# A change to a kernel

A Trainium2 kernel in raw Bass. Each change is traced through the code before it is run; then its result is given, and at the end why.

## The inputs

From the reference program:

~~~python
D_MODEL = 2048
BATCH = 1
SEQ = 256
DEPTH = 2
N_A_LAYERS = max(DEPTH // 2, 1)
N_B_LAYERS = DEPTH - N_A_LAYERS
SSM_EXPAND = 2
D_INNER = SSM_EXPAND * D_MODEL
SSM_HEAD_DIM = 64
SSM_HEADS = D_INNER // SSM_HEAD_DIM
SSM_GROUPS = 8
D_STATE = 128
D_CONV = 4
CHUNK = 128
GN = SSM_GROUPS * D_STATE
CONV_DIM = D_INNER + 2 * GN
D_IN_PROJ = D_INNER + CONV_DIM + SSM_HEADS
ATT_HEAD_DIM = 64
ATT_HEADS = D_MODEL // ATT_HEAD_DIM
KV_HEADS = 4
Q_PER_KV = ATT_HEADS // KV_HEADS
Q_WIDTH = ATT_HEADS * ATT_HEAD_DIM
KV_WIDTH = KV_HEADS * ATT_HEAD_DIM
WINDOW = 128
ROT_DIM = ATT_HEAD_DIM // 4
ROPE_THETA = 500000.0
ALPHA = (2.0 * DEPTH) ** 0.25
BETA = (8.0 * DEPTH) ** -0.25
EPS = 1e-5
DEPTH_2 = 1
N_MIXERS = 2
GRID_W = 64
NA_HEADS = 16
NA_HEAD_DIM = D_MODEL // NA_HEADS
WIN_H = 8
WIN_W = 16
ML_PROJ_FACTOR = 2
ML_INNER = ML_PROJ_FACTOR * D_MODEL
ML_HEADS = 4
ML_HEAD_DIM = ML_INNER // ML_HEADS
ML_QKV_BLOCK = 4
ML_CONV_K = 4
ML_CHUNK = 64
MLP_HIDDEN = 4 * D_MODEL
def setup_inputs(seed=0):
    out = dict(first_inputs(seed))
    for name, value in second_inputs(seed + 1).items():
        if name != "x":
            out[name + "_2"] = value
    return out
def setup_inputs(seed=0):
    import zlib
    import numpy as np
    out = dict(_drawn_inputs(seed))
    spreads = {}
    factors = {'a_conv_b': 5.252,
     'a_norm_w': 7.383,
     'kv_b': 8.0,
     'b_q_bias': 8.0,
     'b_sinks': 8.0,
     'norm_mix_2': 7.775,
     'norm_mlp_2': 9.415,
     'na_q_gain_2': 8.0,
     'na_k_gain_2': 8.0,
     'na_rel_bias_2': 2.903}
    for name, (base, spread) in spreads.items():
        noise = np.random.default_rng([zlib.crc32(name.encode()), seed]).standard_normal(out[name].shape)
        drawn = base * np.exp(spread * noise) if base else spread * noise
        out[name] = __import__('jax').numpy.asarray(drawn.astype(out[name].dtype))
    for name, factor in factors.items():
        out[name] = (out[name] * factor).astype(out[name].dtype)
    return out
~~~

## The kernel

This version passes the check below. Parts that the changes do not touch are left out, as marked.

~~~python
from contextlib import ExitStack
import numpy as np
import concourse.bass as bass
from concourse import mybir
F32 = mybir.dt.float32
F32R = mybir.dt.float32r
I32 = mybir.dt.int32
ALU = mybir.AluOpType
ACT = mybir.ActivationFunctionType
AX_X = mybir.AxisListType.X
P = 128
T = 256
TT = T // P
D = 2048
KT = D // P
PANEL = 512
LINE = 4 * PANEL
NB = PANEL // P
# ... lines 19 to 24 stand in the diff
SSM_HEADS = INNER // HD
GROUPS = 8
HPG = SSM_HEADS // GROUPS
PAIRS = HPG // 2
CONV_DIM = INNER + 2 * GROUPS * P
CONV_TILES = CONV_DIM // P
XS_TILES = INNER // P
B_TILE0, C_TILE0 = XS_TILES, XS_TILES + GROUPS
# ... lines 33 to 44 left out
AH = D // HD
KVH = 4
QPK = AH // KVH
GATE_UNITS = D // PANEL * UPP
AP = AH // 2
# ... lines 50 to 65 left out
NH = 16
ND = D // NH
GW = 64
ROWS = T // GW
WW, WH = 16, 8
NA_SCALE = ND ** -0.5
BW = 2 * WW - 1
PADW = 2 * GW
DIAGS = 2 * ROWS - 1
KEPT_DIAGS = DIAGS - 1
HIDDEN = 4 * D
NV_UNITS = D // PANEL * UPP
# ... lines 78 to 93 left out
HEADS_KEPT, ROOTS = 4, 4
# ... lines 95 to 103 left out
class Steps:
    def __init__(self, sem):
        self.sem, self.n, self.dyn = sem, 0, 0
    def done(self, ins):
        ins.then_inc(self.sem, 1)
        self.n += 1
        return self.n + self.dyn
    def wait(self, eng, value):
        eng.wait_ge(self.sem, value)
# ... lines 113 to 121 left out
def program(nc, xT, x, pos, conv_w, conv_b, dt_bias, a_log, d_skip, norm_w, w_in, w_out, kv_w, kv_b, b_in,
# ... lines 123 to 125 left out
    with es:
        sems = {}
        def S(name):
            if name not in sems:
                sems[name] = es.enter_context(nc.semaphore(name))
            return sems[name]
        cursor = [16512]
        def place(name, shape, dt=F32, at=None):
            size = 4 * int(np.prod(shape[1:]))
            size = (size + 31) // 32 * 32
            if at is None:
                at = cursor[0]
                cursor[0] += size
            assert at + size <= 229344, (name, at, size)
            return nc.alloc_sbuf_tensor_at(name, list(shape), dt, offset=at)
        def align(to):
            cursor[0] = (cursor[0] + to - 1) // to * to
        ident = place("ident", [P, P])
        ones = place("ones", [P, 1])
        nhalf = place("nhalf", [P, TT * NH])
        g2col = place("g2col", [P, KT])
        b2col = place("b2col", [P, KT])
# ... lines 148 to 150 left out
        whi = place("whi", [P, RING, 2, PANEL], F32R)
        wlo = place("wlo", [P, RING, 2, PANEL], F32R)
        xhl = place("xhl", [P, KT, 2, T], F32R)
        xh, xl = xhl[:, :, 0, :], xhl[:, :, 1, :]
        mask = place("mask", [P, 3 * P])
        mask01 = place("mask01", [P, 3 * P])
        gcol = place("gcol", [P, 2, KT])
        bcol = place("bcol", [P, 2, KT])
        rcol = place("rcol", [P, 2, KT])
        stats = place("stats", [P, TT, 4, 6])
# ... lines 161 to 166 stand in the diff
        snk = place("snk", [P, AH])
        nsnk = place("nsnk", [P, AH])
        qg = place("qg", [P, 1])
        kg = place("kg", [P, 1])
        halfpi = place("halfpi", [P, 1])
        ssq = place("ssq", [P, TT])
        rsq = place("rsq", [P, TT])
        rx = place("rx", [P, TT])
# ... lines 175 to 177 left out
        xtok = place("xtok", [P, TT, D])
# ... lines 179 to 189 left out
        xin = place("xin", [P, KT, T], at=yh_at)
# ... lines 191 to 208 left out
        wdt = place("wdt", [P, KT, SSM_HEADS], at=a0)
        wdr = place("wdr", [P, KT, 2 * SSM_HEADS], F32R, at=a0 + 4096)
        dv = {}
        for n, name in enumerate(["dlo", "v", "nab", "dt", "da", "cum", "one"]):
# ... lines 213 to 215 left out
        qt = place("qt", [P, TT, D])
        gT = place("gT", [P, KT, T])
        kvt = place("kvt", [P, TT, PANEL])
        kd = place("kd", [P, TT, KVH, 2, HD])
        oT = place("oT", [P, KT, T])
# ... lines 221 to 229 left out
        xtmp = place("xtmp", [P, 2, 2, T])
# ... lines 231 to 235 left out
        bias = place("bias", [P, NH, KEPT_DIAGS * GW])
# ... lines 237 to 260 left out
        ps = es.enter_context(nc.psum_tensor("ps", [P, 8, PANEL], F32))
        bias_dram = nc.dram_tensor("bias_scratch", [DIAGS * NH, GW, PADW], F32, kind="Internal").ap()
        cum_dram = nc.dram_tensor("cum_scratch", [SSM_HEADS, T], F32, kind="Internal").ap()
# ... lines 264 to 271 left out
        def load_unit(sp, u, dyn, src):
            if u >= RING:
                sp.wait_ge(S("lo_ready"), u + 1 - RING + dyn * 8)
            sp.dma_start(raw[:, u % RING], src).then_inc(S(f"landed{u % RING}"), 16)
        def split_hi(act, u, dyn):
            act.wait_ge(S(f"landed{u % RING}"), 16 * (u // RING + 1) + dyn * (16 * 8 // RING))
            if u >= RING:
                act.wait_ge(S("unit_done"), u + 1 - RING + dyn * 8)
            act.activation(whi[:, u % RING], raw[:, u % RING], ACT.Copy).then_inc(S("hi_ready"), 1)
        def split_lo(dve, u, dyn):
            dve.wait_ge(S("hi_ready"), u + 1 + dyn * 8)
            dve.tensor_tensor(wlo[:, u % RING], raw[:, u % RING], whi[:, u % RING].bitcast(F32),
                              ALU.subtract).then_inc(S("lo_ready"), 1)
        def feature_unit(pe, u, dyn, c, bank, ah, al):
            pe.wait_ge(S("lo_ready"), u + 1 + dyn * 8)
# ... lines 287 to 295 left out
            last.then_inc(S("unit_done"), 1)
        def wide_unit(pe, u, dyn, c, bank):
            pe.wait_ge(S("lo_ready"), u + 1 + dyn * 8)
# ... lines 299 to 309 left out
            last.then_inc(S("unit_done"), 1)
        def token_unit(pe, u, dyn, c, bank, ah, al, kts, halves=None):
            pe.wait_ge(S("lo_ready"), u + 1 + dyn * 8)
            for t in range(2):
                if halves:
                    pe.wait_ge(S(halves[t][0]), halves[t][1])
                k = 2 * c + t
                for m in range(TT):
                    o = ps[:, bank + m, :]
                    x_h = ah[:, k, m * P:(m + 1) * P]
                    x_l = al[:, k, m * P:(m + 1) * P]
                    pe.matmul(o, x_h, whi[:, u % RING, t, :], start=(k == 0), stop=False)
                    pe.matmul(o, x_h, wlo[:, u % RING, t, :], start=False, stop=False)
                    last = pe.matmul(o, x_l, whi[:, u % RING, t, :], start=False, stop=(k == kts - 1))
            last.then_inc(S("unit_done"), 1)
        def token_tail(pe, u, c, bank, ah, al, kts, dyn=0):
            pe.wait_ge(S("lo_ready"), u + TAIL + dyn * 8)
            for m in range(TT):
                o = ps[:, bank + m, :]
                for e in range(TAIL):
                    for t in range(2):
                        k = 2 * (c + e) + t
                        x_h = ah[:, k, m * P:(m + 1) * P]
# ... lines 333 to 336 left out
                    if m == TT - 1:
                        last.then_inc(S("unit_done"), 1)
                if m == 0:
                    last.then_inc(S("first_rows_done"), 1)
        XBC, Z, OUT, KV, Q, GATE = (UNIT0[n] for n in ("xbc", "z", "out", "kv", "q", "gate"))
        WO, NQ, NK, NV, NO, MLP = (UNIT0[n] for n in ("wo", "nq", "nk", "nv", "no", "mlp"))
        END = UNITS
        L_KV, L_Q, L_GATE, L_WO, L_NQ, L_NK, L_NV, L_NO, L_MLP = 0, 1, 5, 9, 13, 17, 21, 25, 29
# ... lines 345 to 347 left out
        def wait(eng, name, value):
            if not isinstance(value, int) or value > 0:
                eng.wait_ge(S(name), value)
# ... lines 351 to 356 left out
        def small_loads(eng, sem):
            def load(some):
                for dst, src in some:
                    eng.dma_start(dst, src).then_inc(S(sem), 16)
# ... lines 361 to 366 left out
        def _(sp):
# ... lines 368 to 378 left out
            def decay_rows(half):
                if half > 1:
                    sp.wait_ge(S("diff_ready"), 2 * (half - 1))
                src = cum_dram[half * HPG // 2:(half + 1) * HPG // 2, :].rearrange("h t -> (h t)")
# ... lines 383 to 408 left out
            with sp.Fori(0, QUARTERS) as q:
# ... lines 410 to 412 left out
                with sp.Fori(0, 4) as i:
                    for c in range(UPP):
                        rows = w2[bass.ds(q * D + c * 2 * P, 2 * P), bass.ds(i * PANEL, PANEL)]
                        load_unit(sp, MLP + 4 * UPP + c, q * 8 + i, rows.rearrange("(t p) n -> p t n", p=P))
            for i in range(3):
                sp.wait_ge(S("x4_ready"), i + 1)
                sp.dma_start(out[:, i * PANEL:(i + 1) * PANEL].rearrange("(m p) n -> p m n", p=P),
                             xtok[:, :, i * PANEL:(i + 1) * PANEL]).then_inc(S("stored"), 16)
            sp.wait_ge(S("x4_rows"), 1)
            sp.dma_start(out[0:P, 3 * PANEL:], xtok[:, 0, 3 * PANEL:]).then_inc(S("stored"), 16)
# ... lines 423 to 427 left out
        def _(pool):
# ... lines 429 to 439 left out
            pool.affine_select(out=ident[:], in_=ident[:], compare_op=ALU.not_equal, fill=1.0, base=0,
# ... lines 441 to 467 left out
            for n in range(DIAGS):
                pool.wait_ge(S("unit_done"), UPP * (BC_PANELS + n))
                rows = slice(n * NH, (n + 1) * NH)
                pool.dma_start(bias_dram[rows], padrow[rows].unsqueeze(1).to_broadcast([NH, GW, PADW]))\
                    .then_inc(S("pad_out"), 16)
            def group_sums(i):
                pool.wait_ge(S("sq_ready"), i + 1)
                pool.tensor_tensor(zs[:, 0:2, :].rearrange("p a b -> p (a b)"), zs[:, 0:2, :].rearrange("p a b -> p (a b)"),
                                   zs[:, 2:4, :].rearrange("p a b -> p (a b)"), ALU.add).then_inc(S("sq_half"), 1)
                pool.wait_ge(S("sq_half"), i + 1)
                pool.tensor_tensor(zs[:, 0, :], zs[:, 0, :], zs[:, 1, :], ALU.add).then_inc(S("sq_summed"), 1)
            def group_rstd(i):
                pool.wait_ge(S("ms_read"), i + 1)
                pool.tensor_tensor(rs2[:], ms2[:], nhalf[:, 0:TT], ALU.pow).then_inc(S("rs_ready"), 1)
            for i in range(GROUPS):
                group_sums(i)
                group_rstd(i)
            pool.wait_ge(S("ms_read"), GROUPS)
            for m in range(TT):
                pool.dma_start(xtok[:, m, :], x[m * P:(m + 1) * P, :]).then_inc(S("xtok_in"), 16)
# ... lines 488 to 493 stand in the diff
                        .then_inc(S("rstd_ready"), 1)
            def rms_rstd(n):
                pool.wait_ge(S("ssq_ready"), n + 1)
                v = g.done(pool.tensor_scalar(var[:], ssq[:], 1.0 / D, RMS_EPS, ALU.mult, ALU.add))
                g.wait(pool, v)
                if n == 0:
                    v = g.done(pool.tensor_tensor(rx[:], var[:], nhalf[:, 0:TT], ALU.pow))
                    g.wait(pool, v)
# ... lines 502 to 509 left out
            pool.wait_ge(S("unit_done"), KV)
            pool.dma_start(kvbias[:], kv_b.rearrange("(a n) -> a n", a=1).to_broadcast([P, PANEL]))\
                .then_inc(S("kvb_in"), 16)
            def norm_rows(layer, first, every, sem):
                for n in range(NORM_PIECES):
                    pool.wait_ge(S("unit_done"), first + every * n)
                    at = n // 2 * PANEL
                    src = (ln_g, ln_b)[n % 2]
                    pool.dma_start(lnrow[:, n % 2, at:at + PANEL],
                                   src[layer:layer + 1, at:at + PANEL].to_broadcast([P, PANEL])).then_inc(S(f"{sem}{n // 2}"), 16)
            for n in range(D // PANEL):
                pool.wait_ge(S("unit_done"), KV + 4 + 2 * n)
                src = q_bias[n * PANEL:(n + 1) * PANEL].rearrange("(a n) -> a n", a=1)
                pool.dma_start(qbias[:, n * PANEL:(n + 1) * PANEL], src.to_broadcast([P, PANEL]))\
# ... lines 524 to 527 left out
            def neighbour_bias(half, n):
                src = bass.AP(bias_dram.tensor, (n + 1 - half) * NH * GW * PADW + GW - 1,
                              [[PADW - 1, GW], [GW * PADW, NH], [1, GW]])
                pool.dma_start(bias[half * GW:(half + 1) * GW, :, n * GW:(n + 1) * GW], src)\
                    .then_inc(S(f"bias_in{half}"), 16)
            def columns_kept(half, first):
                pool.wait_ge(S("nrs_ready" if half else "rx_ready"), 1)
                pool.wait_ge(S(f"bias_in{half}"), 16 * KEPT_DIAGS)
                for n in range(NH // HEADS_KEPT):
                    v = bias[half * GW:(half + 1) * GW, n * HEADS_KEPT:(n + 1) * HEADS_KEPT]\
                        .rearrange("p h (i c) -> p (h i) c", c=GW)
                    rows = HEADS_KEPT * KEPT_DIAGS
                    pool.wait_ge(S("unit_done"), first + 2 * n)
                    lo = v[:, :, 0:GW - WW]
                    a = g.done(pool.affine_select(out=lo, in_=lo, compare_op=ALU.is_ge, fill=NEG, base=WW // 2,
                                                  pattern=[[0, rows], [1, GW - WW]], channel_multiplier=-1))
                    pool.wait_ge(S("unit_done"), first + 2 * n + 1)
                    g.wait(pool, a)
                    hi = v[:, :, WW:]
                    g.done(pool.affine_select(out=hi, in_=hi, compare_op=ALU.is_ge, fill=NEG, base=WW // 2 - 1 - WW,
                                              pattern=[[0, rows], [-1, GW - WW]], channel_multiplier=1))
                g.wait(pool, g.n)
            pool.wait_ge(S("x_ready"), 2 * UPP)
            pool.wait_ge(S("pad_out"), 16 * DIAGS)
            for n in range(KEPT_DIAGS):
                pool.wait_ge(S("unit_done"), WO + UPP + 4 * n)
                neighbour_bias(0, n)
            ln_rstd(1)
            for n in range(KEPT_DIAGS):
                pool.wait_ge(S("unit_done"), NQ + UPP + 2 * n)
# ... lines 558 to 560 left out
            def head_roots(n, h0, h1, ready):
                pool.wait_ge(S("nvar_ready"), ready)
# ... lines 563 to 574 left out
        def _(act):
# ... lines 576 to 579 left out
            for c in range(UPP):
                act.wait_ge(S(f"x_in{c}"), 16)
                act.activation(xh[:, 2 * c:2 * c + 2, :], xin[:, 2 * c:2 * c + 2, :], ACT.Copy).then_inc(S("xh_ready"), 1)
# ... lines 583 to 608 left out
            act.activation(dv["nab"][:], dv["nab"][:], ACT.Ln, bias=ones[0:SSM_HEADS]).then_inc(S("ln_ready"), 1)
# ... lines 610 to 612 left out
            def low_half(n):
                act.wait_ge(S("unit_done"), UPP * (n + 1))
# ... lines 615 to 620 left out
            def decays(p):
# ... lines 622 to 626 left out
                for e in range(2):
                    h = 2 * p + e
                    row = cumb[:, half % 2, 2 * (p % 2) + e, :]
                    act.activation(Dm[:, p % 2, e, 0:T], row, ACT.Relu, scale=-1.0, bias=cumc[:, 0, h:h + 1])
                    last = act.activation(Dm[:, p % 2, e, T:], row[:, P:T], ACT.Relu, scale=-1.0,
                                          bias=cumc[:, 1, h:h + 1])
# ... lines 633 to 635 left out
                act.activation(v, v, ACT.Exp, scale=-1.0).then_inc(S("exp_done"), 1)
            def gate_rows(g):
                act.wait_ge(S("unit_done"), Z + UPP * (g + 1))
# ... lines 639 to 672 left out
                    output_hi(GROUPS - 1)
            for c in range(2 * UPP):
                split_hi(act, OUT + RING + 2 * UPP + c, 0)
                if c == UPP:
                    act.wait_ge(S("ang_ready"), 1)
                    act.wait_ge(S("halfpi_ready"), 1)
                    act.activation(cs[:, 1], ang[3][:, 1], ACT.Sin)
                    act.activation(cs[:, 0], ang[4][:, 1], ACT.Sin, scale=-1.0, bias=halfpi[:]).then_inc(S("cs_ready"), 1)
# ... lines 681 to 686 stand in the diff
                for n in range(2):
# ... lines 688 to 699 stand in the diff
                    if c + ENTRY_AHEAD < UPP:
                        scaled(prod, c + ENTRY_AHEAD, gain, shift)
            entry_panel(KV, 0, gcol[:, 0, :], bcol[:, 0, :])
            def splits(first, n, panel=None):
                with act.Fori(0, n) as i:
                    for c in range(UPP):
                        split_hi(act, first + RING + c, i)
                    if panel:
                        panel(i)
            def turned(kp):
                act.wait_ge(S("xt_mm"), UPP * 2 + kp + 1)
                bank = X3_LATE[kp] if kp in X3_LATE else 4 + kp % 4
                for n in range(2):
                    k = 2 * kp + n
                    last = act.activation(xh[:, k, :], ps[:, bank, n * T:(n + 1) * T], ACT.Copy,
                                          scale=rcol[:, 1, k:k + 1])
                last.then_inc(S("xh_turned"), 1)
            def gate_silu(n):
                act.wait_ge(S("unit_done"), GATE + (n + 1) * UPP)
# ... lines 719 to 729 left out
            def weights(p):
                act.wait_ge(S("nm_ready"), p + 1)
                for e in range(2):
                    for c, v in enumerate((Pm[:, p % 2, e, 0:P], Pm[:, p % 2, e, P:3 * P])):
                        act.activation(v, v, ACT.Exp, bias=nm[:, p, c, e:e + 1], scale=SWA_SCALE,
# ... lines 735 to 745 left out
            def gated_hi(n):
                act.wait_ge(S("gated"), n + 1)
                act.activation(xh[:, 2 * n:2 * n + 2, :], oT[:, 2 * n:2 * n + 2, :], ACT.Copy).then_inc(S("og_hi"), 1)
# ... lines 749 to 771 left out
            def squares(n):
                for m in (1, 0):
                    if n == 0:
                        act.wait_ge(S("x2_ready"), 1)
                    else:
                        act.wait_ge(S("x3_ready"), D // PANEL)
                    last = act.activation(junk[:, m], xtok[:, m, :], ACT.Square, accum_out=ssq[:, m:m + 1])
                last.then_inc(S("ssq_ready"), 1)
            act.wait_ge(S("g2_ready"), 2)
            entry_panel(NQ, 2, g2col, b2col)
            def rows(dst, n, u0, l0):
                act.wait_ge(S("unit_done"), u0 + (n + 1) * UPP)
                par = (l0 + n) % 2
                for m in range(TT):
                    last = act.activation(dst[:, m, n * PANEL:(n + 1) * PANEL], ps[:, 2 * par + m, :], ACT.Copy)
                last.then_inc(S(f"acc_free{par}"), 1)
# ... lines 788 to 809 left out
            def v_rows(n):
                par = (L_NV + n) % 2
                act.wait_ge(S("unit_done"), NV + (n + 1) * UPP)
                act.wait_ge(S("rx_ready"), 1)
                for m in range(TT):
                    last = act.activation(nqt[:, m, n * PANEL:(n + 1) * PANEL], ps[:, 2 * par + m, :], ACT.Copy,
                                          scale=rx[:, m:m + 1])
# ... lines 817 to 830 left out
            def n_out(h):
                act.wait_ge(S("no_mm"), h + 1)
                src = ps[:, 7, (h % 2) * T:(h % 2 + 1) * T]
                if h < 2 * UNITS_AHEAD:
                    act.activation(ofirst[h // 2][:, h % 2, 0, :], src, ACT.Copy).then_inc(S("no_first"), 1)
                elif h < NH_LATE:
                    act.activation(oraw[h // 2][:, h % 2, :], src, ACT.Copy).then_inc(S("no_read"), 1)
                else:
                    act.activation(xh[:, h, :], src, ACT.Copy).then_inc(S("no_late"), 1)
# ... lines 840 to 843 left out
            for j in range(NSLOTS):
# ... lines 845 to 847 left out
                if j == NV_UNITS - 1:
                    act.wait_ge(S("unit_done"), NO)
# ... lines 850 to 874 left out
            def hidden_low(n, dyn):
                act.wait_ge(S("unit_done"), MLP + (n + 1) * UPP + dyn * (8 * UPP))
# ... lines 877 to 897 left out
        def _(pe):
# ... lines 899 to 960 left out
            def y_pair(p):
# ... lines 962 to 966 left out
                c0 = (p % 2) * T
# ... lines 968 to 989 left out
            def group(g):
                y_at = Y_AT if g else FIRST_Y_AT
                for j in range(UPP):
# ... lines 993 to 999 left out
                    feature_unit(pe, Z + g * UPP + j, 0, j, Z_BANKS[g % 2], xh, xl)
# ... lines 1001 to 1023 left out
            def out_pair(i, first, last=False):
                for par in range(2):
# ... lines 1026 to 1030 left out
                    for c in range(2 * UPP):
# ... lines 1032 to 1036 left out
                        if last and par == 1 and c >= 2 * UPP - TAIL:
                            if c == 2 * UPP - TAIL:
                                token_tail(pe, OUT + D // PANEL * 2 * UPP - TAIL, c, 2 * par, yh, yl, XS_TILES)
                            continue
                        token_unit(pe, OUT + 2 * UPP * par + c, i * 4, c, 2 * par, yh, yl, XS_TILES)
            out_pair(0, True)
            out_pair(1, False, last=True)
            def turn(prod, src, first=0, end=UPP, late=False):
                for kp in range(first, end):
                    if not late:
                        wait(pe, "x_ready", UPP * prod + kp - 3)
                    bank = X3_LATE[kp] if late else 4 + kp % 4
                    for n in range(2):
                        for m in range(TT):
                            k = 2 * kp + n
# ... lines 1052 to 1057 stand in the diff
                    acc_free(par, ACC_BASE[par] + (l0 + s_) // 2 + i)
                    for c in range(UPP):
                        pe.wait_ge(S("x_ready"), UPP * prod + c + 1)
                        if tail and c >= UPP - TAIL:
                            if c == UPP - TAIL:
                                pe.wait_ge(S("x_ready"), UPP * prod + UPP)
                                token_tail(pe, first + s_ * UPP + c, c, 2 * par, xh, xl, KT)
                            continue
                        token_unit(pe, first + s_ * UPP + c, i * 2, c, 2 * par, xh, xl, KT)
# ... lines 1067 to 1072 left out
                    panel(0, 0)
                    panel(1, 0)
                else:
                    with pe.Fori(0, n // 2) as i:
                        panel(0, i)
                        panel(1, i)
            def identity_products(n):
                for _ in range(n):
                    pe.transpose(ps[:, 7, 0:P], ident[:], ident[:])
# ... lines 1082 to 1087 stand in the diff
                identity_products(10)
# ... lines 1089 to 1103 stand in the diff
                for n in range(2):
                    for e in range(2):
                        for m in range(TT):
                            last = pe.transpose(ps[:, 4 + n, e * T + m * P:e * T + (m + 1) * P],
                                                kd[:, m, 2 * n + e].rearrange("p a b -> p (a b)"), ident[:])
                    last.then_inc(S("k_mm"), 1)
            def queries_turned(p):
                pe.wait_ge(S("rope_done"), p // PPK + 1)
                if p == 0:
                    pe.wait_ge(S("k_turned"), 2)
                for m in range(TT):
                    last = pe.transpose(ps[:, 4 + m, 3 * P:4 * P], qt[:, m, p * P:(p + 1) * P], ident[:])
# ... lines 1116 to 1127 left out
            def weights_turned(p):
                pe.wait_ge(S("p_scaled"), p + 1)
                wait(pe, "pts_ready", p)
                for i in range(6):
                    to = ps[:, 6, i * P:(i + 1) * P] if i < 4 else ps[:, 7, (i - 2) * P:(i - 1) * P]
                    last = pe.transpose(to, Pm[:, p % 2, i // 3, i % 3 * P:(i % 3 + 1) * P], ident[:])
                last.then_inc(S("pt_ready"), 1)
            def values(p):
# ... lines 1136 to 1138 left out
                c0 = 0
                for m, lo in ((0, 0), (1, P)):
                    for e in range(2):
                        r_ = HD * e
                        w = PTm[:, e, 0:T] if m == 0 else PTm[:, e, T:3 * P]
                        last = pe.matmul(ps[r_:r_ + HD, 7, c0 + lo:c0 + T], kvt[:, m, k0:k0 + HD], w, start=(m == 0),
                                         stop=(m == 1), skip_group_check=True)
                last.then_inc(S("o_done"), 1)
            for j in range(ASLOTS):
# ... lines 1148 to 1152 left out
                if j < GATE_AT:
                    pe.wait_ge(S("x_ready"), UPP)
                    token_unit(pe, Q + j, 0, c, 2 * par, xh, xl, KT)
                elif j < WO_AT:
                    feature_unit(pe, Q + j, 0, c, 2 * par, xh, xl)
                else:
                    pe.wait_ge(S("x_ready"), UPP + c + 1)
# ... lines 1160 to 1177 left out
            def heads_turned(src, first, n0, n1, ready):
                pe.wait_ge(S("n_scaled"), ready)
# ... lines 1180 to 1227 left out
            def first_unit(u, c, bank):
                pe.wait_ge(S("lo_ready"), u + 1)
                for t in range(2):
                    for m in range(TT):
                        o = ps[:, bank + m, :]
                        x_h, x_l = (ofirst[c][:, t, e, m * P:(m + 1) * P] for e in range(2))
# ... lines 1234 to 1236 left out
                last.then_inc(S("unit_done"), 1)
# ... lines 1238 to 1242 left out
            for j in range(NSLOTS):
# ... lines 1244 to 1247 left out
                if j >= NV_UNITS:
                    pe.wait_ge(S("x_ready"), UPP * 3 + c + 1)
# ... lines 1250 to 1264 left out
            for n in (1, 2):
                par = (L_NO + n) % 2
                acc_free(par, ACC_BASE[par] + (L_NO + n) // 2)
                for c in range(UPP):
                    pe.wait_ge(S("x_ready"), UPP * 3 + c + 1)
                    output_unit(NO + n * UPP + c, c, 2 * par)
            def x3_turned(kp):
                pe.wait_ge(S("x3_ready"), kp // 2 + 1)
# ... lines 1273 to 1279 left out
            def up_panel(n, q, first=False):
                pe.wait_ge(S("down_read"), q * 4 + 2 * (n % 2) + 2)
                pe.wait_ge(S("hidden_read"), q * 4 + n + 1)
                if first:
                    pe.wait_ge(S("x_ready"), UPP * 4 + UPP - len(X3_LATE))
                for c in range(UPP):
                    pe.wait_ge(S("x_ready"), UPP * 4 + c + 1)
# ... lines 1287 to 1304 left out
        def _(dve):
            d = Steps(S("dve_step"))
            dve.sem_inc(S("acc_free0"), 1)
            dve.sem_inc(S("acc_free1"), 1)
            for c in range(UPP):
                dve.wait_ge(S("xh_ready"), c + 1)
                dve.tensor_tensor(xl[:, 2 * c:2 * c + 2, :], xin[:, 2 * c:2 * c + 2, :],
                                  xh[:, 2 * c:2 * c + 2, :].bitcast(F32), ALU.subtract).then_inc(S("xl_ready"), 1)
                split_lo(dve, c, 0)
            dve.wait_ge(S("wdh_ready"), 1)
            dve.tensor_tensor(wdr[:, :, SSM_HEADS:], wdt[:], wdr[:, :, 0:SSM_HEADS].bitcast(F32),
                              ALU.subtract).then_inc(S("wdl_ready"), 1)
# ... lines 1317 to 1322 left out
            def conv(i, par, t0, wide=False):
                st = [None] * NB
                for k in range(KCONV):
                    for n in range(NB):
                        t = t0 + n
                        src = zs[:, n, :] if wide else ps[:, 2 * par + n // 2, (n % 2) * T:(n % 2 + 1) * T]
# ... lines 1329 to 1349 left out
            def conv_panel(n, dyn, par, t0, more):
                dve.wait_ge(S("unit_done"), XBC + UPP * (n + 1) + dyn * UPP)
# ... lines 1352 to 1391 left out
            def inputs_scaled(g, c):
# ... lines 1393 to 1395 left out
                src = ps[:, 6, :].rearrange("p (h d) -> p h d", d=HD)
                scale = dtt[:, c, g * HPG:(g + 1) * HPG].unsqueeze(2).to_broadcast([P, HPG, HD])
# ... lines 1398 to 1406 left out
            def y_read(p):
                dve.wait_ge(S("y_done"), p - p % 2 + 2)
                v = xbc[:, p, :]
                dve.scalar_tensor_tensor(v, v, dcol[:, p:p + 1], ps[:, 3, (p % 2) * T:(p % 2 + 1) * T],
                                         ALU.mult, ALU.add).then_inc(S("y_read"), 1)
# ... lines 1412 to 1429 left out
            def output_lo(g):
                dve.wait_ge(S("yh_ready"), g + 1)
                dve.tensor_tensor(tile(yl, g * NB, NB), tile(xbc, g * NB, NB), tile(yh, g * NB, NB).bitcast(F32),
                                  ALU.subtract).then_inc(S("yl_ready"), 1)
# ... lines 1434 to 1468 left out
            def residual(i, m, par):
                v = xtok[:, m, bass.ds(i * PANEL, PANEL)]
                s = d.done(dve.scalar_tensor_tensor(v, v, ALPHA, ps[:, 2 * par + m, :], ALU.mult, ALU.add))
# ... lines 1472 to 1475 left out
            def norm_stats(m):
                d.wait(dve, d.n)
                dve.bn_aggr(mv[:, m, :], stats[:, m].rearrange("p a b -> p (a b)")).then_inc(S("mv_ready"), 1)
            def angles():
# ... lines 1480 to 1488 left out
                s = d.done(dve.tensor_scalar(kk, th, 1.0 / (2 * np.pi), 1.5 * 2 ** 23, ALU.mult, ALU.add))
                d.wait(dve, s)
                s = d.done(dve.tensor_scalar(kk, kk, 1.5 * 2 ** 23, None, ALU.subtract))
                d.wait(dve, s)
                c1 = 6.28125
                c2 = float(np.float32(np.round((2 * np.pi - c1) * 2 ** 21) / 2 ** 21))
                c3 = 2 * np.pi - c1 - c2
                for src, c_, dst in ((th, c1, rr), (rr, c2, r1), (r1, c3, r2)):
                    s = d.done(dve.scalar_tensor_tensor(dst, kk, -c_, src, ALU.mult, ALU.add))
                    d.wait(dve, s)
                dve.scalar_tensor_tensor(ang[4][:, 1], r2, -1.0, r2, ALU.mult, ALU.max).then_inc(S("ang_ready"), 1)
            def out_panel(i, par, first, last=False):
                for c in range(2 * UPP - TAIL if last else 2 * UPP):
                    split_lo(dve, OUT + RING + 2 * UPP * par + c, i * 4)
# ... lines 1503 to 1516 left out
                        output_lo(GROUPS - 1)
                if first:
                    dve.wait_ge(S("xtok_in"), 32)
                if last:
                    return
                dve.wait_ge(S("unit_done"), OUT + 2 * UPP * (par + 1) + i * 4 * UPP)
                for m in range(TT):
                    residual(i * 2 + par, m, par)
# ... lines 1525 to 1532 stand in the diff
                for m in range(TT):
                    if m == 0:
                        dve.wait_ge(S("first_rows_done"), n + 1)
                    else:
                        dve.wait_ge(S("unit_done"), end)
                    residual(D // PANEL - 1, m, par)
                    norm_stats(m)
# ... lines 1540 to 1581 stand in the diff
                for n in range(2):
                    k = 2 * kp + n
                    last = dve.scalar_tensor_tensor(xl[:, k, :], ps[:, bank, n * T:(n + 1) * T],
                                                    rcol[:, 1, k:k + 1], xh[:, k, :].bitcast(F32),
                                                    ALU.mult, ALU.subtract)
                last.then_inc(S("x_ready"), 1)
            dve.wait_ge(S("unit_done"), KV + UPP)
            dve.wait_ge(S("kvb_in"), 16)
            for m in range(TT):
                s = d.done(dve.tensor_tensor(kvt[:, m, :], ps[:, m, :], kvbias[:], ALU.add))
# ... lines 1592 to 1594 left out
            def rotate(t, heads):
# ... lines 1596 to 1604 left out
                dve.tensor_tensor(x1, a, b, ALU.subtract)
                return d.done(dve.tensor_tensor(x2, c, e, ALU.add))
            s = rotate(kvt[:, :, 0:KVH * HD], KVH)
            d.wait(dve, s)
            for m in range(TT):
                src = kvt[:, m, 0:KVH * HD].rearrange("p (h d) -> p h d", d=HD).unsqueeze(2)\
                    .to_broadcast([P, KVH, 2, HD])
                last = dve.tensor_copy(kd[:, m], src)
# ... lines 1613 to 1616 left out
            def norm_row(i, sem, out):
                at, m, b = i // (2 * TT), i // 2 % TT, i % 2
                v, w = xtok[:, m, at * PANEL:(at + 1) * PANEL], lnrow[:, b, at * PANEL:(at + 1) * PANEL]
                dve.wait_ge(S(f"{sem}{at}"), 32)
                if b:
                    d.wait(dve, scaled_row[0])
                s = d.done(dve.tensor_tensor(v, v, w, (ALU.mult, ALU.add)[b]))
                scaled_row[0] = s
                if i == 2 * TT * D // PANEL - 1:
# ... lines 1626 to 1628 left out
            def query_panel(n):
                par = (L_Q + n) % 2
                dve.wait_ge(S("unit_done"), Q + (n + 1) * UPP)
# ... lines 1632 to 1640 left out
            def maximum(p):
# ... lines 1642 to 1655 left out
                dve.tensor_tensor(skd[:, p], nm[:, p], sink, ALU.subtract).then_inc(S("nm_ready"), 1)
            def scaled_weights(p):
                dve.wait_ge(S("p_ready"), p + 1)
                s = d.done(dve.tensor_tensor(rs[:, p], rs[:, p], esk[:, p], ALU.add))
# ... lines 1660 to 1662 left out
                for c, v in enumerate((Pm[:, p % 2, :, 0:P], Pm[:, p % 2, :, P:3 * P])):
# ... lines 1664 to 1672 left out
            def gated_lo(n):
                dve.wait_ge(S("og_hi"), n + 1)
                dve.tensor_tensor(xl[:, 2 * n:2 * n + 2, :], oT[:, 2 * n:2 * n + 2, :],
                                  xh[:, 2 * n:2 * n + 2, :].bitcast(F32), ALU.subtract).then_inc(S("x_ready"), 1)
            for j in range(ASLOTS):
                split_lo(dve, Q + RING + j, 0)
# ... lines 1679 to 1693 left out
            def wo_panel(i, s_, split=True, last=False):
                if split:
                    for c in range(UPP - TAIL if last else UPP):
                        split_lo(dve, WO + RING + s_ * UPP + c, i * 2)
                if last:
                    return
                dve.wait_ge(S("unit_done"), WO + (s_ + 1) * UPP + i * (2 * UPP))
                for m in range(TT):
                    residual(i * 2 + s_, m, (L_WO + s_) % 2)
            wo_panel(0, 0, False)
            wo_panel(0, 1)
            wo_panel(1, 0)
            for dst, src in ((g2col, gcol), (b2col, bcol)):
# ... lines 1707 to 1713 stand in the diff
                    par = (l0 + s_) % 2
                    for c in range(UPP if split else 0):
                        split_lo(dve, u0 + RING + s_ * UPP + c, i * 2)
                        if more:
                            more(c)
                    dve.wait_ge(S(f"acc_free{par}"), 1 + ACC_BASE[par] + (l0 + s_) // 2 + 1 + i)
                    for m in range(TT):
                        v = src[:, m, bass.ds(i * (2 * PANEL) + s_ * PANEL, PANEL)]
                        s = d.done(dve.tensor_tensor(nsq[:, m], v, v, ALU.mult))
                        d.wait(dve, s)
                        d.done(dve.tensor_reduce(nss[:, n, m, bass.ds(i * (2 * NB) + s_ * NB, NB)],
                                                 nsq[:, m].rearrange("p (h d) -> p h d", d=ND), AX_X, ALU.add))
# ... lines 1726 to 1731 left out
                else:
                    def queries_scaled(c):
                        if c in (3, 5):
                            scale_heads(0, nqt, 0, NH, 1, rows=(c // 2 - 1,))
# ... lines 1736 to 1744 left out
            def variances(n, h0, h1):
                d.wait(dve, d.n)
                dve.wait_ge(S("rx_ready"), 1)
                for m in range(TT):
                    last = dve.tensor_scalar(nvar[:, n, m, h0:h1], nss[:, n, m, h0:h1], rxs[:, m:m + 1], RMS_EPS,
                                             ALU.mult, ALU.add)
                last.then_inc(S("nvar_ready"), 1)
            def scale_heads(n, t, h0, h1, ready, rows=range(TT)):
                if 0 in rows:
                    dve.wait_ge(S("nrs_ready"), ready)
# ... lines 1755 to 1757 left out
                for m in rows:
# ... lines 1759 to 1761 left out
                if TT - 1 in rows:
                    d.wait(dve, s)
                    dve.sem_inc(S("n_scaled"), 1)
            head_squares(0, nqt, NQ, L_NQ)
# ... lines 1766 to 1787 left out
            def n_out(h):
                src = ps[:, 7, (h % 2) * T:(h % 2 + 1) * T]
# ... lines 1790 to 1797 left out
                if h % 2:
                    dve.wait_ge(S("no_read"), h + 1)
                    dve.sem_inc(S("x_ready"), 1)
            def kept_lo(n):
                dve.wait_ge(S("no_hi"), n - UNITS_AHEAD + 1)
                dve.tensor_tensor(xl[:, 2 * n:2 * n + 2, :], oraw[n][:], xh[:, 2 * n:2 * n + 2, :].bitcast(F32),
                                  ALU.subtract).then_inc(S("x_ready"), 1)
# ... lines 1805 to 1830 left out
            for n in range(D // PANEL):
# ... lines 1832 to 1837 left out
                dve.wait_ge(S("unit_done"), NO + (n + 1) * UPP)
# ... lines 1839 to 1856 left out
            def hidden_lo(n, dyn):
                dve.wait_ge(S("ah_ready"), n + 1 + dyn * 4)
                dve.tensor_tensor(tile(al, n * NB, NB), sq[:].rearrange("p a b -> p (a b)"),
                                  tile(ah, n * NB, NB).bitcast(F32), ALU.subtract).then_inc(S("a_ready"), 1)
            def down(n, dyn, final):
                if final and n == 3:
                    for at, m, c0, c1 in ((0, 0, 0, PANEL), (1, 1, 0, PANEL // 2), (2, 1, PANEL // 2, PANEL)):
                        if at == 0:
                            dve.wait_ge(S("first_rows_done"), 3)
                        if at == 1:
                            dve.wait_ge(S("unit_done"), MLP + (5 + n) * UPP + dyn * (8 * UPP))
# ... lines 1868 to 1871 left out
                dve.wait_ge(S("unit_done"), MLP + (5 + n) * UPP + dyn * (8 * UPP))
# ... lines 1873 to 1922 left out
~~~

## The check

Each version is built for the chip and then run in the instruction-level simulator with its race detector on. The run must end, and the outputs must be finite and agree with the reference within bounds. A version can fail by a data race, a semaphore race, a deadlock, NaN or inf, wrong values, a read of memory that it has not written, or a refusal by the build. The simulator fills memory that was never written with NaN and refuses most reads of bytes that still belong to an earlier tile. The race detector takes semaphore waits and drains, with what follows from them, as order. Queue order serves between TensorE's matmuls and transposes, except in the row-tile case below; on another engine it does not order a compute instruction's write after an earlier compute instruction's read, whatever the distance. It also counts as data races, when nothing orders them, two engines on one PSUM bank and 32-partition quadrant, reads included; two matmuls from different row tiles of one tiling mode into one bank and quadrant; and two Pool instructions in which different Q7 cores both read or both write the same 16 partitions, the cores being counted from each operand's start partition. A wait on an engine's compute instruction covers its earlier compute instructions. Most reads of SBUF or PSUM bytes last written under another tensor's name are refused, padding included.

## Change 1, to the kernel above

~~~diff
--- before.py
+++ after.py
@@ -19,6 +19,7 @@
 RING = 4
 UPP = KT // 2
 ENTRY_AHEAD = 3
+FIRST_BANKS = (4, 7)
 NEG = -1e30
 INNER = 2 * D
 HD = 64
@@ -161,6 +162,7 @@
         mv = place("mv", [P, TT, 2])
         var = place("var", [P, TT])
         rstd = place("rstd", [P, TT])
+        nmr = place("nmr", [P, 1])
         eps = place("eps", [P, 1])
         posi = place("posi", [P, TT], I32)
         cs = place("cs", [P, 2, TT, HALF])
@@ -488,6 +490,8 @@
             def ln_rstd(n):
                 for m in range(TT):
                     pool.wait_ge(S("mv_ready"), TT * n + m + 1)
+                    if m == 0 and n > 0:
+                        pool.wait_ge(S("xhat0"), n * (D // PANEL - 1))
                     v = g.done(pool.tensor_scalar_add(var[:, m:m + 1], mv[:, m, 1:2], LN_EPS))
                     g.wait(pool, v)
                     pool.tensor_tensor(rstd[:, m:m + 1], var[:, m:m + 1], nhalf[:, m:m + 1], ALU.pow)\
@@ -681,6 +685,11 @@
             with act.Fori(2, D // PANEL) as i:
                 for c in range(2 * UPP):
                     split_hi(act, OUT + RING + c, i * 2)
+            def first_scaled(prod, gain, shift):
+                for n, bank in enumerate(FIRST_BANKS):
+                    act.wait_ge(S("xt_first"), prod + n + 1)
+                    act.activation(xh[:, n, :], ps[:, bank, 0:T], ACT.Identity, bias=shift[:, n:n + 1],
+                                   scale=gain[:, n:n + 1]).then_inc(S("xh_first"), 1)
             def scaled(prod, kp, gain, shift):
                 act.wait_ge(S("xt_mm"), UPP * (prod // 2) + kp + 1)
                 wait(act, "x_ready", UPP * prod + kp - 1 if kp > 1 or prod else 0)
@@ -688,12 +697,14 @@
                     k = 2 * kp + n
                     last = act.activation(xtmp[:, kp % 2, n, :], ps[:, 4 + kp % 4, n * T:(n + 1) * T], ACT.Identity,
                                           bias=shift[:, k:k + 1], scale=gain[:, k:k + 1])
-                    if kp == 0:
-                        last.then_inc(S("xtmp_first"), 1)
-                if kp > 0:
-                    last.then_inc(S("xtmp_ready"), 1)
+                last.then_inc(S("xtmp_ready"), 1)
             def entry_panel(first, prod, gain, shift):
-                for kp in range(ENTRY_AHEAD):
+                act.wait_ge(S("nmr_ready"), prod // 2 + 1)
+                for at in range(1, D // PANEL):
+                    v = xtok[:, 0, at * PANEL:(at + 1) * PANEL]
+                    act.activation(v, v, ACT.Identity, bias=nmr[:], scale=rstd[:, 0:1]).then_inc(S("xhat0"), 1)
+                first_scaled(prod, gain, shift)
+                for kp in range(1, ENTRY_AHEAD):
                     scaled(prod, kp, gain, shift)
                 for c in range(UPP):
                     split_hi(act, first + RING + c, 0)
@@ -1052,6 +1063,30 @@
                             last = pe.transpose(ps[:, bank, n * T + m * P:n * T + (m + 1) * P],
                                                 src[:, m, k * P:(k + 1) * P], ident[:])
                     last.then_inc(S("xt_mm"), 1)
+            def first_turned(prod, src, other):
+                wait(pe, "x_ready", UPP * prod - 3)
+                for n in range(2):
+                    for to, sem in ((FIRST_BANKS[n], "xt_first"), (other + n, "xt_copy" if n == 0 else "xt_mm")):
+                        for m in range(TT):
+                            last = pe.transpose(ps[:, to, m * P:(m + 1) * P], src[:, m, n * P:(n + 1) * P], ident[:])
+                        last.then_inc(S(sem), 1)
+            def first_token_unit(u, bank, prod, between):
+                pe.wait_ge(S("lo_ready"), u + 1)
+                for t in range(2):
+                    pe.wait_ge(S("xh_first"), prod + t + 1)
+                    for m in range(TT):
+                        x_h = xh[:, t, m * P:(m + 1) * P]
+                        pe.matmul(ps[:, bank + m, :], x_h, whi[:, u % RING, t, :], start=(t == 0), stop=False)
+                        pe.matmul(ps[:, bank + m, :], x_h, wlo[:, u % RING, t, :], start=False, stop=False)
+                    if t == 0:
+                        between()
+                        pe.wait_ge(S("x_first"), prod // 2 + 1)
+                    else:
+                        pe.wait_ge(S("x_ready"), UPP * prod + 1)
+                    for m in range(TT):
+                        last = pe.matmul(ps[:, bank + m, :], xl[:, t, m * P:(m + 1) * P], whi[:, u % RING, t, :],
+                                         start=False, stop=False)
+                last.then_inc(S("unit_done"), 1)
             def token_panels(first, l0, n, prod, tail=False):
                 def panel(s_, i, tail=False):
                     par = (l0 + s_) % 2
@@ -1082,6 +1117,8 @@
             def entry_panel(first, l0, prod, before):
                 def turned(kp):
                     pe.wait_ge(S("xhat_ready"), before + kp // 2 + 1)
+                    if kp > 1:
+                        pe.wait_ge(S("xhat0"), prod // 2 * (D // PANEL - 1) + kp // 2)
                     turn(prod, xtok, kp, kp + 1)
                 par = l0 % 2
                 acc_free(par, ACC_BASE[par] + l0 // 2)
@@ -1089,15 +1126,19 @@
                 pe.wait_ge(S("mv_ready"), prod + 2)
                 identity_products(8)
                 pe.wait_ge(S("rstd_ready"), prod + 2)
-                identity_products(4)
-                for kp in range(4):
-                    turned(kp)
+                identity_products(2)
+                pe.wait_ge(S("xhat_first"), prod // 2 + 1)
+                first_turned(prod, xtok, 2 * (1 - par))
                 for c in range(UPP):
+                    if c == 0:
+                        first_token_unit(first, 2 * par, prod, lambda: turned(1))
+                        turned(2)
+                        turned(3)
+                        continue
                     ready = ("x_ready", UPP * prod + c + 1)
-                    token_unit(pe, first + c, 0, c, 2 * par, xh, xl, KT,
-                               halves=(ready if c else ("x_first", prod // 2 + 1), ready))
-                    if c + 4 < UPP:
-                        turned(c + 4)
+                    token_unit(pe, first + c, 0, c, 2 * par, xh, xl, KT, halves=(ready, ready))
+                    if c + 3 < UPP:
+                        turned(c + 3)
             entry_panel(KV, L_KV, 0, 0)
             def keys_turned():
                 pe.wait_ge(S("k_ready"), 1)
@@ -1525,8 +1566,12 @@
             def xhat(n, m, at):
                 if at == 0:
                     dve.wait_ge(S("rstd_ready"), TT * n + m + 1)
-                v = xtok[:, m, at * PANEL:(at + 1) * PANEL]
-                last = dve.tensor_scalar(v, v, mv[:, m, 0:1], rstd[:, m:m + 1], ALU.subtract, ALU.mult)
+                parts = ((0, 2 * P), (2 * P, PANEL)) if (m, at) == (TT - 1, 0) else ((0, PANEL),)
+                for c0, c1 in parts:
+                    v = xtok[:, m, at * PANEL + c0:at * PANEL + c1]
+                    last = dve.tensor_scalar(v, v, mv[:, m, 0:1], rstd[:, m:m + 1], ALU.subtract, ALU.mult)
+                    if c1 < PANEL:
+                        last.then_inc(S("xhat_first"), 1)
                 if m == TT - 1:
                     last.then_inc(S("xhat_ready"), 1)
             def last_rows(n, end, par):
@@ -1540,42 +1585,48 @@
                     if m == 0:
                         split_lo(dve, end - TAIL + RING, 0)
                         xhat(n, 0, 0)
+                        if n > 0:
+                            dve.wait_ge(S("xhat0"), n * (D // PANEL - 1))
+                        dve.scalar_tensor_tensor(nmr[:], mv[:, 0, 0:1], -1.0, rstd[:, 0:1], ALU.mult, ALU.mult)\
+                           .then_inc(S("nmr_ready"), 1)
             out_panel(0, 0, True)
             out_panel(0, 1, False)
             out_panel(1, 0, False)
             out_panel(1, 1, False, last=True)
             last_rows(0, KV, 1)
+            def first_scaled(prod, other, first, gain, shift):
+                for n, sem in enumerate(("x_first", "x_ready")):
+                    if n == 0:
+                        dve.wait_ge(S("xt_copy"), prod // 2 + 1)
+                    else:
+                        dve.wait_ge(S("xt_mm"), first + 1)
+                    s = d.done(dve.tensor_scalar(xtmp[:, 0, n], ps[:, other + n, 0:T], gain[:, n:n + 1],
+                                                 shift[:, n:n + 1], ALU.mult, ALU.add))
+                    d.wait(dve, s)
+                    dve.wait_ge(S("xh_first"), 2 * (first // UPP) + n + 1)
+                    dve.tensor_tensor(xl[:, n, :], xtmp[:, 0, n], xh[:, n, :].bitcast(F32), ALU.subtract)\
+                       .then_inc(S(sem), 1)
             def scaled(prod, kp, first):
-                if kp == 0:
-                    for n, sem in enumerate(("x_first", "x_ready")):
-                        dve.wait_ge(S("xtmp_first"), 2 * (first // UPP) + n + 1)
-                        hi, lo = xh[:, n, :], xl[:, n, :]
-                        s = d.done(dve.tensor_copy(hi, xtmp[:, 0, n]))
-                        d.wait(dve, s)
-                        dve.tensor_tensor(lo, xtmp[:, 0, n], hi.bitcast(F32), ALU.subtract).then_inc(S(sem), 1)
-                    return
                 dve.wait_ge(S("xtmp_ready"), (UPP - 1) * (first // UPP) + kp)
                 hi, lo = xh[:, 2 * kp:2 * kp + 2, :], xl[:, 2 * kp:2 * kp + 2, :]
                 s = d.done(dve.tensor_copy(hi, xtmp[:, kp % 2]))
                 d.wait(dve, s)
                 dve.tensor_tensor(lo, xtmp[:, kp % 2], hi.bitcast(F32), ALU.subtract).then_inc(S("x_ready"), 1)
-            def entry_panel(n, first, prod, rows=None):
-                for m, at in ((0, 1), (1, 0), (1, 1), (0, 2), (1, 2)):
-                    xhat(n, m, at)
-                scaled(prod, 0, UPP * n)
-                xhat(n, 0, 3)
+            def entry_panel(n, first, prod, other, gain, shift):
+                xhat(n, 1, 0)
+                first_scaled(prod, other, UPP * n, gain, shift)
+                xhat(n, 1, 1)
+                scaled(prod, 1, UPP * n)
+                xhat(n, 1, 2)
+                scaled(prod, 2, UPP * n)
+                split_lo(dve, first - 2 + RING, 0)
                 xhat(n, 1, 3)
-                for kp in range(1, ENTRY_AHEAD):
-                    scaled(prod, kp, UPP * n)
-                for c in (2, 1):
-                    split_lo(dve, first - c + RING, 0)
+                split_lo(dve, first - 1 + RING, 0)
                 for c in range(UPP):
                     if c + ENTRY_AHEAD < UPP:
                         scaled(prod, c + ENTRY_AHEAD, UPP * n)
                     split_lo(dve, first + RING + c, 0)
-                    if rows and c == UPP - ENTRY_AHEAD:
-                        rows()
-            entry_panel(0, KV, 0)
+            entry_panel(0, KV, 0, 2 - 2 * (L_KV % 2), gcol[:, 0, :], bcol[:, 0, :])
             def turned(kp):
                 dve.wait_ge(S("xh_turned"), kp + 1)
                 bank = X3_LATE[kp] if kp in X3_LATE else 4 + kp % 4
@@ -1707,7 +1758,8 @@
                 dve.tensor_tensor(dst[:], src[:, 1, :], rcol[:, 0, :], ALU.mult).then_inc(S("g2_ready"), 1)
             wo_panel(1, 1, last=True)
             last_rows(1, NQ, (L_WO + 1) % 2)
-            entry_panel(1, NQ, 2)
+            dve.wait_ge(S("g2_ready"), 2)
+            entry_panel(1, NQ, 2, 2 - 2 * (L_NQ % 2), g2col, b2col)
             s = d.done(dve.tensor_scalar(qg[:], qg[:], NA_SCALE, None, ALU.mult))
             def head_squares(n, src, u0, l0):
                 def panel(i, s_, split=True, more=None):
~~~

### Trace

1. Hunks in diff order.
- `FIRST_BANKS = (4, 7)`: PSUM banks for the first two transposes.
- `nmr` [P,1], 32 bytes of SBUF after rounding.
- Pool `ln_rstd`: waits `xhat0` >= 3 before n=1, m=0.
- ACT `first_scaled`: PSUM banks 4 and 7 to `xh[:,0:2]`, `xh_first`. `scaled` always counts `xtmp_ready`. ACT `entry_panel` normalises row block 0, panels 1..3, with `xhat0`.
- PE `first_turned` (banks 4, 7, other, other+1; `xt_first`, `xt_copy`, `xt_mm`) and `first_token_unit`.
- PE `entry_panel`: new order, waits on `xhat0` and `xhat_first`.
- DVE `xhat` split in two for (1,0); `nmr` computed in `last_rows`; `first_scaled` via `xtmp[:,0,n]`; new order; g2 wait before NQ.

2. Do both sides name the same "other" banks? KV: L_KV=0, par=0, PE passes 2*(1-0)=2, DVE 2-0=2. NQ: L_NQ=13, par=1, PE 0, DVE 2-2=0. They agree, and the accumulators use 0,1 and then 2,3.

3. Are the other banks free? Before KV, `last_rows(0, KV, 1)` reads 2 and 3 in `residual`. Before NQ the parity is (9+1)%2=0, banks 0 and 1. PE waits `mv_ready` prod+2, i.e. 2 and 4. `norm_stats` does `d.wait(dve, d.n)` before `bn_aggr`, so both residual reads are complete. The next panel to write those banks (Q in 2,3) follows KV units that waited for `x_ready`, which DVE raised after both PSUM reads. Closed.

4. Can two engines meet in a bank? PE writes 4, other, 7, other+1 in turn, each signalled by its own last transpose: `xt_first` 1, `xt_copy` 1, `xt_first` 2, `xt_mm` 1. ACT reads 4 and 7, DVE reads other and other+1, each after its signal. `turned(1)` writes 5 and `turned(2)` 6. `turned(3)` writes 7, after `first_token_unit` waited for `xh_first` prod+2, the end of the ACT read of 7. `turned(4)` writes 4, also after it. `turned(5)`, `turned(6)`, `turned(7)` wait inside `turn` for `x_ready` 8*prod+2, +3, +4, which cover the scaling of kp 1, 2, 3 in banks 5, 6, 7. The warm-up transposes in bank 7 come earlier on the same PE queue, which the check accepts as order between TensorE instructions. Closed.

5. Does every counter match?
- `xt_first` and `xh_first`: two per entry, awaited as prod+n+1 = 1,2 then 3,4; the DVE form 2*(first//UPP)+n+1 gives 1,2 then 3,4.
- `xt_mm`: one from `first_turned`, seven from `turn`, eight per entry. DVE waits first+1 = 1 then 9. ACT at kp=1 waits 2 then 10.
- `xtmp_ready`: kp 1..7, seven per entry; DVE waits 7n+kp.
- `xhat0`: three per entry; PE waits 3*(prod//2)+kp//2, so kp 2,3 need panel 1 and kp 6,7 panel 3, matching columns 2kp*128.
- `xhat_first`: only the part with c1=256 is below PANEL, so one per entry.
- `x_ready`: one from `first_scaled` n=1 and seven from `scaled`, eight as before.

Each new semaphore has one incrementing engine. Closed.

6. Is the normalisation right? `nmr` = mean * -1.0 * rstd, and ACT computes rstd*x + nmr, equal to (x-mean)*rstd. Panel 0 of row block 0 is done by DVE; ACT does `range(1, D // PANEL)`; DVE does row block 1 in all four panels. No panel is done twice or missed. PE reads columns 0..255 after `xhat_first`. `turned(1)` reads 256..511 after `xhat_ready` 1, raised by the second part.

7. Can ACT write `xtok[:,0,...]` too early? It waits for `nmr_ready`, raised after `residual(3,0)`, `bn_aggr` and the `rstd_ready` wait on DVE, so writes and statistics reads of row block 0 are over. DVE's later `norm_row` writes come after its waits for `xtmp_ready`, raised by ACT instructions behind the three passes. Closed.

8. Reuse of `rstd` and `nmr` at n=1. Pool waits `xhat0` >= 3 before rewriting `rstd[:,0]`. DVE waits the same before rewriting `nmr`. `rstd[:,1]` has only DVE readers, finished before `mv_ready` 4. ACT sees Pool's `rstd` through DVE's `rstd_ready` wait and `nmr_ready`. No cycle arises: the third ACT pass of entry 0 needs only `nmr_ready` 1.

9. `xtmp` slot 0 is now written by DVE. It then waits on its step before the subtract, as the Trainium skill's warning on Vector same-engine read-after-write demands. ACT overwrites slot 0 at kp=2 after `x_ready` 8*prod+1, past both subtracts. DVE's writes at entry 1 follow its own reads of entry 0 through many `d.wait`s. Slot 1 at kp=1, prod=2 waits `x_ready` 16. Closed.

10. `xh[:,0:2]` is written by ACT, `xl` by DVE. Both come after a PE signal behind every WO or Z matmul. DVE waits for `xh_first` before reading xh. ACT's single fused rounding may differ from DVE's value in the last bit, but lo = `xtmp` - xh absorbs it, so hi+lo still follows DVE's value up to the lo rounding. Values hold.

11. Accumulation: the t=0 high product starts each bank with start=True, while `between()` transposes into bank 5. The Trainium skill says `first_mm` clears only its own 2 KiB bank, so the partial sums survive. All three products per t are added for both m. Closed.

12. Deadlock, first trips. DVE: `xhat(1,0)`, `first_scaled`, needing PE's `first_turned` and ACT's `xh_first`. PE's `turned(1)` needs `xhat_ready` 1, already given. ACT `scaled(1)` needs `xt_mm` 2, from `turned(1)`. ACT `scaled(2)` needs `turned(2)`, after the first unit, which needs only `x_first` and `x_ready` +1 from DVE. Unit 1 needs `lo_ready` first+2: with TAIL=3 (from the old splits first-2, first-1) `last_rows` gave it. Unit 2 needs first+3, split after `scaled(2)`. Middle: unit 3 needs `x_ready` +4, whose ACT side waits in `split_hi(first+4)` for unit first alone. Last: `turned(7)` at c=4 needs `x_ready` +4 and `xhat_ready` 4. No cycle.

13. Does DVE have `gcol` and `bcol` loaded at KV? The loads and their waits are in omitted lines. ACT read them at this point before, and DVE has since waited for many ACT `hi_ready` counts, so an early ACT wait would carry over; this cannot be fully settled. For NQ, `dve.wait_ge(S("g2_ready"), 2)` covers DVE's own writes.

14. Legality: ACT and DVE read PSUM and write SBUF; the two pointer scalars are both fp32; `nmr` uses two SBUF inputs starting at partition 0. Growth is 32 bytes, and the total cannot be formed.

15. No fault follows from the printed lines. The riskiest new access is ACT's read of bank 7 against `turned(3)`, closed by `pe.wait_ge(S("xh_first"), prod + t + 1)`. Some doubt remains over the unseen load wait for `gcol` and the free space. The forecast is a pass.

Verdict before the run: it passes the check (chance of passing: 82 in 100).

### Result

The version passed the check.

## Why change 1 passed

A near version failed with a data race:

~~~text
PsumBankConflict: PSUM bank conflict (core 0): DVE READ(ps) and the earlier PE WRITE(ps) both use PSUM bank 4, partitions 0-31, and nothing orders them: the earlier instruction is PE instruction #4487 and engine DVE is only synchronized with PE instructions through #4485.
Prior Instruction I-9437 :  PE Matmult out=[dt.float32@ps_set+2432:[[4096, 128], [1, 128]]] in=[dt.float32@ident_49_set:[[128, 128], [1, 128]], dt.float32@xtok_81_set+2176:[[4096, 128], [1, 128]]] start_tensor_calc=True stop_tensor_calc=True is_transpose=True tile_size=(128, 128) tile_position=(0, 0)  update:S[xt_mm]++1
[cut]
~~~

From that version to this one (the hunks that bear on the fault; 2 others are left out):

~~~diff
--- before.py
+++ after.py
@@ -20,4 +20,5 @@
 UPP = KT // 2
 ENTRY_AHEAD = 3
+FIRST_BANKS = (4, 7)
 NEG = -1e30
 INNER = 2 * D
@@ -686,10 +687,7 @@
                     split_hi(act, OUT + RING + c, i * 2)
             def first_scaled(prod, gain, shift):
-                for n in range(2):
-                    if n == 0:
-                        act.wait_ge(S("xt_first"), prod // 2 + 1)
-                    else:
-                        act.wait_ge(S("xt_mm"), UPP * (prod // 2) + 1)
-                    act.activation(xh[:, n, :], ps[:, 4, n * T:(n + 1) * T], ACT.Identity, bias=shift[:, n:n + 1],
+                for n, bank in enumerate(FIRST_BANKS):
+                    act.wait_ge(S("xt_first"), prod + n + 1)
+                    act.activation(xh[:, n, :], ps[:, bank, 0:T], ACT.Identity, bias=shift[:, n:n + 1],
                                    scale=gain[:, n:n + 1]).then_inc(S("xh_first"), 1)
             def scaled(prod, kp, gain, shift):
@@ -1065,8 +1063,13 @@
                             last = pe.transpose(ps[:, bank, n * T + m * P:n * T + (m + 1) * P],
                                                 src[:, m, k * P:(k + 1) * P], ident[:])
-                        if kp == 0 and n == 0 and prod < 4:
-                            last.then_inc(S("xt_first"), 1)
                     last.then_inc(S("xt_mm"), 1)
-            def first_token_unit(u, bank, prod):
+            def first_turned(prod, src, other):
+                wait(pe, "x_ready", UPP * prod - 3)
+                for n in range(2):
+                    for to, sem in ((FIRST_BANKS[n], "xt_first"), (other + n, "xt_copy" if n == 0 else "xt_mm")):
+                        for m in range(TT):
+                            last = pe.transpose(ps[:, to, m * P:(m + 1) * P], src[:, m, n * P:(n + 1) * P], ident[:])
+                        last.then_inc(S(sem), 1)
+            def first_token_unit(u, bank, prod, between):
                 pe.wait_ge(S("lo_ready"), u + 1)
                 for t in range(2):
@@ -1127,9 +1128,9 @@
                 pe.wait_ge(S("rstd_ready"), prod + 2)
                 identity_products(2)
-                turned(0)
-                turned(1)
+                pe.wait_ge(S("xhat_first"), prod // 2 + 1)
+                first_turned(prod, xtok, 2 * (1 - par))
                 for c in range(UPP):
                     if c == 0:
-                        first_token_unit(first, 2 * par, prod)
+                        first_token_unit(first, 2 * par, prod, lambda: turned(1))
                         turned(2)
                         turned(3)
@@ -1594,11 +1595,11 @@
             out_panel(1, 1, False, last=True)
             last_rows(0, KV, 1)
-            def first_scaled(prod, first, gain, shift):
+            def first_scaled(prod, other, first, gain, shift):
                 for n, sem in enumerate(("x_first", "x_ready")):
                     if n == 0:
-                        dve.wait_ge(S("xt_first"), first // UPP + 1)
+                        dve.wait_ge(S("xt_copy"), prod // 2 + 1)
                     else:
                         dve.wait_ge(S("xt_mm"), first + 1)
-                    s = d.done(dve.tensor_scalar(xtmp[:, 0, n], ps[:, 4, n * T:(n + 1) * T], gain[:, n:n + 1],
+                    s = d.done(dve.tensor_scalar(xtmp[:, 0, n], ps[:, other + n, 0:T], gain[:, n:n + 1],
                                                  shift[:, n:n + 1], ALU.mult, ALU.add))
                     d.wait(dve, s)
@@ -1612,7 +1613,7 @@
                 d.wait(dve, s)
                 dve.tensor_tensor(lo, xtmp[:, kp % 2], hi.bitcast(F32), ALU.subtract).then_inc(S("x_ready"), 1)
-            def entry_panel(n, first, prod, gain, shift):
+            def entry_panel(n, first, prod, other, gain, shift):
                 xhat(n, 1, 0)
-                first_scaled(prod, UPP * n, gain, shift)
+                first_scaled(prod, other, UPP * n, gain, shift)
                 xhat(n, 1, 1)
                 scaled(prod, 1, UPP * n)
@@ -1626,5 +1627,5 @@
                         scaled(prod, c + ENTRY_AHEAD, UPP * n)
                     split_lo(dve, first + RING + c, 0)
-            entry_panel(0, KV, 0, gcol[:, 0, :], bcol[:, 0, :])
+            entry_panel(0, KV, 0, 2 - 2 * (L_KV % 2), gcol[:, 0, :], bcol[:, 0, :])
             def turned(kp):
                 dve.wait_ge(S("xh_turned"), kp + 1)
@@ -1759,5 +1760,5 @@
             last_rows(1, NQ, (L_WO + 1) % 2)
             dve.wait_ge(S("g2_ready"), 2)
-            entry_panel(1, NQ, 2, g2col, b2col)
+            entry_panel(1, NQ, 2, 2 - 2 * (L_NQ % 2), g2col, b2col)
             s = d.done(dve.tensor_scalar(qg[:], qg[:], NA_SCALE, None, ALU.mult))
             def head_squares(n, src, u0, l0):
~~~

The riskiest place is the pair of first transposes, whose results ACT and DVE both read at once. The near version put both halves of `kp == 0` in bank 4. DVE waited only for `xt_first`, raised after the n=0 half, then read `ps[:, 4, n * T:(n + 1) * T]`. PE went on writing the n=1 half.

The message names that write. Output offset 2432 is 4*512 + 384, bank 4, n=1, m=1. Input offset 2176 is 2048 + 128, row block 1, k=1, and it raises `xt_mm`. DVE was ordered only through PE #4485, likely the `xt_first` transpose, while the write is #4487. The columns differ, but the rule, stated in the check and in the Trainium skill's PSUM page, goes by bank and 32-partition quadrant, reads included.

Here `first_turned` writes four separate banks: 4, `other`, 7 and `other + 1`, each with its own completion signal. ACT reads 4 and 7; DVE reads `other` and `other + 1`. This also removes the ACT and DVE reads of one bank, a second conflict that no message shows (not run). `other` is 2 for KV and 0 for NQ, the accumulators being in 0, 1 and 2, 3. Bank 7 is rewritten by `turned(3)` only after `pe.wait_ge(S("xh_first"), prod + t + 1)` at t=1.

On a chip. No chip run of this version is shown, and a pass in the simulator leaves that open.

The trace in hindsight. The forecast was right. Step 4 decided it, with steps 2 and 3 for the borrowed banks; their numbers recount correctly.

Step 12 is false where it says the first unit "needs only x_first and x_ready +1 from DVE": it also waits for `lo_ready` at first+1, and its `between()` call waits for `xhat_ready`. Both come from earlier DVE instructions, so no cycle follows.

Step 12's "TAIL=3" is inferred, since that constant is not printed. Step 13 rested on omitted load waits and a likely carry-over through ACT, and step 14 left the space total open. The pass settles both doubts for the check.

To carry over. When a change lets a second engine read the first part of a transposed result early, compare PSUM banks and quadrants rather than columns: the signal must follow every PE write to that bank and quadrant that does not itself wait for the read, and two reading engines need separate banks or quadrants, or an order.
